# Feed-forward up-projection: deferred PSUM evacuation for group 0, look-ahead for the x sums, later operand preparation, and a longer in-order section

A Trainium2 kernel in Tile, reviewed for correctness before it was run.

## The reference

~~~python
import jax, jax.numpy as jnp
from jax import lax
import numpy as np
D_MODEL = 1024
BATCH = 1
SEQ = 1024
DEPTH = 1
N_ATT_HEADS = 8
ATT_HEAD_DIM = 64
ATT_WIDTH = N_ATT_HEADS * ATT_HEAD_DIM
KV_LATENT = 128
IDX_HEADS = 4
IDX_DIM = 64
TOPK_MAX = 256
Q_BLOCK = 128
N_MLP_GROUPS = 8
MLP_GROUP_DIM = 64
MLP_WIDTH = N_MLP_GROUPS * MLP_GROUP_DIM
CHUNK = 128
MIX_WIDTH = ATT_WIDTH + MLP_WIDTH
D_FF = 2816
DEEPNORM_ALPHA = float((2 * DEPTH) ** 0.25)
DEEPNORM_BETA = float((8 * DEPTH) ** -0.25)
LN_EPS = 1e-5
IN_COLS = ATT_WIDTH + KV_LATENT + IDX_HEADS * IDX_DIM + IDX_DIM + IDX_HEADS + 2 * MLP_WIDTH
SPLITS = tuple(np.cumsum([ATT_WIDTH, KV_LATENT, IDX_HEADS * IDX_DIM, IDX_DIM, IDX_HEADS]).tolist())
kernel_name = "hybrid_dsa_gmlp_macaron_deepnorm"
def _layernorm(x, g, b):
    xf = x.astype(jnp.float32)
    mu = jnp.mean(xf, axis=-1, keepdims=True)
    var = jnp.mean(jnp.square(xf - mu), axis=-1, keepdims=True)
    y = (xf - mu) * lax.rsqrt(var + LN_EPS)
    return (y * g.astype(jnp.float32) + b.astype(jnp.float32)).astype(x.dtype)
def _rmsnorm(x, g):
    xf = x.astype(jnp.float32)
    y = xf * lax.rsqrt(jnp.mean(jnp.square(xf), axis=-1, keepdims=True) + LN_EPS)
    return (y * g.astype(jnp.float32)).astype(x.dtype)
def _swiglu(x, w1, w3, w2):
    return (jax.nn.silu(x @ w1) * (x @ w3)) @ w2
def _sparse_attention(q, c, qi, ki, wi, w_uk, w_uv, topk):
    B, L = q.shape[0], q.shape[1]
    q_abs = jnp.einsum('blhd,hcd->blhc', q, w_uk) * (ATT_HEAD_DIM ** -0.5)
    wi_s = wi.astype(jnp.float32) * (IDX_HEADS ** -0.5)
    ki_f = ki.astype(jnp.float32)
    key_pos = jnp.arange(L)
    def block(i):
        start = i * Q_BLOCK
        qa = lax.dynamic_slice_in_dim(q_abs, start, Q_BLOCK, axis=1)
        qib = lax.dynamic_slice_in_dim(qi, start, Q_BLOCK, axis=1)
        wib = lax.dynamic_slice_in_dim(wi_s, start, Q_BLOCK, axis=1)
        t = start + jnp.arange(Q_BLOCK)
        causal = key_pos[None, :] <= t[:, None]
        logit = jnp.einsum('bqhd,bsd->bqhs', qib.astype(jnp.float32), ki_f) * (IDX_DIM ** -0.5)
        score = jnp.einsum('bqh,bqhs->bqs', wib, jax.nn.relu(logit))
        score = jnp.where(causal[None], score, -jnp.inf)
        _, sel = lax.top_k(score, topk)
        c_sel = jax.vmap(lambda cb, ib: cb[ib])(c, sel)
        valid = sel <= t[None, :, None]
        sc = jnp.einsum('bqhc,bqkc->bqhk', qa.astype(jnp.float32), c_sel.astype(jnp.float32))
        sc = jnp.where(valid[:, :, None, :], sc, -jnp.inf)
        p = jax.nn.softmax(sc, axis=-1).astype(c.dtype)
        o_lat = jnp.einsum('bqhk,bqkc->bqhc', p, c_sel)
        return jnp.einsum('bqhc,hcd->bqhd', o_lat, w_uv)
    out = lax.map(block, jnp.arange(L // Q_BLOCK))
    return out.transpose(1, 0, 2, 3, 4).reshape(B, L, ATT_WIDTH)
def _chunked_gmlp(z, gln_g, gln_b, ws, bs):
    B, L = z.shape[0], z.shape[1]
    z = jax.nn.gelu(z)
    u, v = jnp.split(z, 2, axis=-1)
    v = _layernorm(v, gln_g, gln_b)
    v = v.reshape(B, L // CHUNK, CHUNK, N_MLP_GROUPS, MLP_GROUP_DIM)
    tri = jnp.tril(jnp.ones((CHUNK, CHUNK), dtype=bool))
    ws_c = jnp.where(tri[None], ws, jnp.zeros_like(ws))
    sv = jnp.einsum('gts,bnsgd->bntgd', ws_c, v) + bs.T[None, None, :, :, None]
    return u * sv.reshape(B, L, MLP_WIDTH)
def _mixer(h, w_in, kv_norm_g, w_uk, w_uv, gln_g, gln_b, ws, bs, w_out, topk):
    B, L, _ = h.shape
    proj = h @ w_in
    q, c, qi, ki, wi, z = jnp.split(proj, SPLITS, axis=-1)
    q = q.reshape(B, L, N_ATT_HEADS, ATT_HEAD_DIM)
    c = _rmsnorm(c, kv_norm_g)
    qi = qi.reshape(B, L, IDX_HEADS, IDX_DIM)
    att = _sparse_attention(q, c, qi, ki, wi, w_uk, w_uv, topk)
    gm = _chunked_gmlp(z, gln_g, gln_b, ws, bs)
    return jnp.concatenate([att, gm], axis=-1) @ w_out
def setup_inputs(seed: int = 0) -> dict:
    key = jax.random.key(seed)
    ks = jax.random.split(key, 24)
    f32 = jnp.float32
    def nrm(k, shape, scale):
        return jax.random.normal(k, shape, f32) * scale
    def gain(k, shape):
        return 1.0 + 0.01 * jax.random.normal(k, shape, f32)
    L_ = DEPTH
    return {
        "x": jax.random.normal(ks[0], (BATCH, SEQ, D_MODEL), f32),
        "ffn1_w1": nrm(ks[1], (L_, D_MODEL, D_FF), D_MODEL ** -0.5),
        "ffn1_w3": nrm(ks[2], (L_, D_MODEL, D_FF), D_MODEL ** -0.5),
        "ffn1_w2": nrm(ks[3], (L_, D_FF, D_MODEL), DEEPNORM_BETA * D_FF ** -0.5),
        "ln1_g": gain(ks[4], (L_, D_MODEL)),
        "ln1_b": nrm(ks[5], (L_, D_MODEL), 0.01),
        "w_in": nrm(ks[6], (L_, D_MODEL, IN_COLS), D_MODEL ** -0.5),
        "kv_norm_g": gain(ks[7], (L_, KV_LATENT)),
        "w_uk": nrm(ks[8], (L_, N_ATT_HEADS, KV_LATENT, ATT_HEAD_DIM), KV_LATENT ** -0.5),
        "w_uv": nrm(ks[9], (L_, N_ATT_HEADS, KV_LATENT, ATT_HEAD_DIM), DEEPNORM_BETA * KV_LATENT ** -0.5),
        "gmlp_ln_g": gain(ks[10], (L_, MLP_WIDTH)),
        "gmlp_ln_b": nrm(ks[11], (L_, MLP_WIDTH), 0.01),
        "gmlp_ws": nrm(ks[12], (L_, N_MLP_GROUPS, CHUNK, CHUNK), 0.5 * CHUNK ** -0.5),
        "gmlp_bs": gain(ks[13], (L_, N_MLP_GROUPS, CHUNK)),
        "w_out": nrm(ks[14], (L_, MIX_WIDTH, D_MODEL), DEEPNORM_BETA * MIX_WIDTH ** -0.5),
        "ln2_g": gain(ks[15], (L_, D_MODEL)),
        "ln2_b": nrm(ks[16], (L_, D_MODEL), 0.01),
        "ffn2_w1": nrm(ks[17], (L_, D_MODEL, D_FF), D_MODEL ** -0.5),
        "ffn2_w3": nrm(ks[18], (L_, D_MODEL, D_FF), D_MODEL ** -0.5),
        "ffn2_w2": nrm(ks[19], (L_, D_FF, D_MODEL), DEEPNORM_BETA * D_FF ** -0.5),
        "ln3_g": gain(ks[20], (L_, D_MODEL)),
        "ln3_b": nrm(ks[21], (L_, D_MODEL), 0.01),
    }
def reference(x, ffn1_w1, ffn1_w3, ffn1_w2, ln1_g, ln1_b, w_in, kv_norm_g, w_uk, w_uv,
              gmlp_ln_g, gmlp_ln_b, gmlp_ws, gmlp_bs, w_out, ln2_g, ln2_b,
              ffn2_w1, ffn2_w3, ffn2_w2, ln3_g, ln3_b):
    L = x.shape[1]
    topk = min(TOPK_MAX, L // 4)
    for l in range(DEPTH):
        x = _layernorm(DEEPNORM_ALPHA * x + 0.5 * _swiglu(x, ffn1_w1[l], ffn1_w3[l], ffn1_w2[l]),
                       ln1_g[l], ln1_b[l])
        m = _mixer(x, w_in[l], kv_norm_g[l], w_uk[l], w_uv[l], gmlp_ln_g[l], gmlp_ln_b[l],
                   gmlp_ws[l], gmlp_bs[l], w_out[l], topk)
        x = _layernorm(DEEPNORM_ALPHA * x + m, ln2_g[l], ln2_b[l])
        x = _layernorm(DEEPNORM_ALPHA * x + 0.5 * _swiglu(x, ffn2_w1[l], ffn2_w3[l], ffn2_w2[l]),
                       ln3_g[l], ln3_b[l])
    return x
_first_inputs = setup_inputs
def setup_inputs(seed=0):
    import zlib
    import numpy as np
    out = dict(_first_inputs(seed))
    spreads = {}
    factors = {'ln1_g': 5.562,
     'ln1_b': 5.116,
     'kv_norm_g': 47.356,
     'gmlp_ln_g': 64.0,
     'gmlp_ln_b': 64.0,
     'gmlp_bs': 44.023,
     'ln2_g': 26.398,
     'ln2_b': 25.997,
     'ln3_g': 35.149,
     'ln3_b': 32.42}
    for name, (base, spread) in spreads.items():
        noise = np.random.default_rng([zlib.crc32(name.encode()), seed]).standard_normal(out[name].shape)
        drawn = base * np.exp(spread * noise) if base else spread * noise
        out[name] = __import__('jax').numpy.asarray(drawn.astype(out[name].dtype))
    for name, factor in factors.items():
        out[name] = (out[name] * factor).astype(out[name].dtype)
    return out
_narrow_inputs = setup_inputs
def setup_inputs(seed=0):
    out = dict(_narrow_inputs(seed))
    wider = {'gmlp_ln_g': 9.99,
     'gmlp_ln_b': 10.02,
     'gmlp_bs': 5.24,
     'ln2_g': 4.62,
     'ln2_b': 4.68,
     'ln3_g': 6.66,
     'ln3_b': 6.7}
    for name, times in wider.items():
        mean = out[name].mean()
        out[name] = (mean + times * (out[name] - mean)).astype(out[name].dtype)
    return out
_drawn_inputs = setup_inputs
def setup_inputs(seed=0):
    import zlib
    import numpy as np
    out = dict(_drawn_inputs(seed))
    spreads = {}
    factors = {}
    for name, (base, spread) in spreads.items():
        noise = np.random.default_rng([zlib.crc32(name.encode()), seed]).standard_normal(out[name].shape)
        drawn = base * np.exp(spread * noise) if base else spread * noise
        out[name] = __import__('jax').numpy.asarray(drawn.astype(out[name].dtype))
    for name, factor in factors.items():
        out[name] = (out[name] * factor).astype(out[name].dtype)
    return out
~~~

## The kernel before

This version passed the check below.

Parts that the change does not touch are left out, as marked.

~~~python
from contextlib import ExitStack
import concourse.bass as bass
import concourse.tile as tile
from concourse import mybir
from concourse.masks import make_identity
F32 = mybir.dt.float32
F32R = mybir.dt.float32r
I32 = mybir.dt.int32
BF16 = mybir.dt.bfloat16
I8 = mybir.dt.int8
AF = mybir.ActivationFunctionType
ALU = mybir.AluOpType
AX = mybir.AxisListType
PAR = {'NP': 21, 'NW': 2, 'NB': 15, 'P0': 3, 'B': [0, 0, 0, 0, 0, 0, 0, 2], 'C': [0, 1, 0, 0, 0, 0, 1, 0], 'Q': [6, 0, 0, 1], 'W': [1, 4, 1, 3, 3, 4, 0, 0], 'A': [3, 0, 4, 3, 2, 3, 0, 5, 2, 0, 3, 1, 0, 1, 0, 2], 'L': 3, 'PN': [1, 1, 1, 1], 'E': 4, 'O': [0, 1, 2, 3], 'AQ': 4, 'D4': 2, 'M7': 2, 'NK': [2, 4, 6, 8], 'AK': 5, 'TP': 0, 'CUT': [384, 0, 512, 256], 'LS': 12, 'LX': 5, 'LP': 5, 'LE': [0, 0, 1, 1, 1, 0, 1], 'SE': 0, 'TE': 1, 'HE': 0, 'W2S': 0, 'W2L': 0, 'HL': 0, 'CV': 1, 'WO': 11, 'S6': 1, 'WJ': 8, 'HJ': 8, 'EO': 1, 'EN': 1, 'PX': [1, 2, 2], 'SI': 1, 'FG': 6, 'XR': [0, 2, 0, 0, 0, 1, 0, 1], 'QA': [0, 0, 0, 1, 0, 0, 0, 1, 0, 1, 0, 0, 0, 0, 0, 0], 'HT': 3, 'KO': [7, 5, 4, 6], 'K1': [1, 1], 'K1B': [4], 'K2': [2], 'K2B': [], 'S1': 1, 'LG': [1, 1, 0, 0, 1, 0, 1, 1, 1, 1, 0, 1, 1, 1], 'XV': [0, 1, 1, 0, 0, 0, 1]}
P = 128
T = 1024
D = 1024
KD = D // P
NT = T // P
HALF = 512
DFF = 2816
NF = DFF // P
NH = 8
EPS = 1e-5
BIG = float(2 ** 100)
ALPHA = float(2 ** 0.25)
N_PAGES = PAR["NP"]
N_W = PAR["NW"]
N_BIG = PAR["NB"]
EARLY = 4
class Net:
    def __init__(self, ctx, nc, tc, ins, out):
        self.nc, self.tc, self.ins, self.out = nc, tc, ins, out
        pool = lambda name, **kw: ctx.enter_context(tc.tile_pool(name=name, **kw))
# ... lines 35 to 40 left out
        self.ident = self.const.tile([P, P], F32, tag="ident", name="ident")
        make_identity(nc, self.ident)
        self.mhalf = self.const.tile([P, NT], F32, tag="mhalf", name="mhalf")
        nc.gpsimd.memset(self.mhalf, -0.5)
    def large(self, s, shape, dt=F32R):
        return self.work.tile(list(shape), dt, tag="big", bufs=N_BIG, name=self.name(s))
# ... lines 47 to 49 left out
    def page(self, s, shape=(P, 1024), dt=F32):
        return self.work.tile(list(shape), dt, tag="page", bufs=N_PAGES, name=self.name(s))
# ... lines 52 to 54 left out
    def raw(self, s, shape=(P, 1024)):
        return self.work.tile(list(shape), F32, tag="w", bufs=N_W, name=self.name(s))
    def small(self, s, w):
        return self.work.tile([P, w], F32, tag=f"s{w}", bufs=16 if w == 1 else 6, name=self.name(s))
    def marks(self, engine, n):
        return self.work.tile([P, 1024], I8, tag=engine, bufs=1, name=self.name(engine))[:, :n]
    def bank(self, s):
        return self.psum.tile([P, HALF], F32, tag="one", bufs=4, name=self.name(s))
    def banks(self, s):
        return self.psum.tile([P, 2 * HALF], F32, tag="two", bufs=2, name=self.name(s))
    def split(self, src, hi, lo, eng=None):
        nc = self.nc
        nc.scalar.activation(hi, src, AF.Copy)
        (eng or nc.vector).tensor_tensor(lo, src, hi.bitcast(F32), ALU.subtract)
    def split_far(self, ps, hi, lo):
        nc = self.nc
# ... lines 71 to 73 left out
        nc.scalar.activation(hi, t, AF.Copy)
        nc.gpsimd.tensor_tensor(lo, t, hi.bitcast(F32), ALU.subtract)
    def load_w(self, src, s, shape=(P, 1024), eng=None, page=False):
        raw = self.raw(s, shape)
        self.nc.sync.dma_start(raw, src)
        if page:
            hi, lo = self.page(s + "h", shape, F32R), self.page(s + "l", shape, F32R)
        else:
            hi, lo = self.both(s, shape)
        self.split(raw, hi, lo, eng)
# ... lines 84 to 106 left out
    def layernorm(self, dst, src, g, b, cut=0):
# ... lines 108 to 118 left out
            V.scalar_tensor_tensor(nm, mv[:, 0:1], -1.0, rs, ALU.mult, ALU.mult)
            s = slice(0, cut)
            nc.scalar.activation(dst[:, s], src[:, s], AF.Identity, bias=nm, scale=rs)
            nc.gpsimd.tensor_tensor(dst[:, s], dst[:, s], g[:, s], ALU.mult)
            nc.gpsimd.tensor_tensor(dst[:, s], dst[:, s], b[:, s], ALU.add)
        s = slice(cut, n)
        V.scalar_tensor_tensor(dst[:, s], src[:, s], mv[:, 0:1], g[:, s], ALU.subtract, ALU.mult)
        V.scalar_tensor_tensor(dst[:, s], dst[:, s], rs, b[:, s], ALU.mult, ALU.add)
    def rows(self, name):
        src = self.ins[name]
        n = src.shape[-1]
        t = self.page(name, (P, n))
        self.nc.sync.dma_start(t, src.partition_broadcast(P))
        return t
    def to_act(self, t, src):
        if t % 4 == 0:
            self.new_act(t // 4)
        two = self.banks("tr") if t < 4 else None
        for q in range(2):
            ps = self.bank("tr") if t >= 4 else two[:, q * HALF : (q + 1) * HALF]
            for j in range(4):
                k = 4 * q + j
                self.nc.tensor.transpose(ps[:, j * P : (j + 1) * P], src[:, k * P : (k + 1) * P], self.ident)
            ps = ps.rearrange("p (k c) -> p k c", k=4)
            self.split(ps, *(y[:, t % 4] for y in self.act[t // 4, q]))
    def engine(self, n):
        return [self.nc.vector, self.nc.gpsimd][n]
    def parts(self, src, eng):
        hi, lo = (self.page(n, tuple(src.shape), F32R) for n in ("hi", "lo"))
        self.split(src, hi, lo, eng)
        return hi, lo
    def in_order(self, n=2):
        if n == 0:
            return ExitStack()
        return self.tc.manual_schedule(engines={mybir.EngineType.Activation, mybir.EngineType.DVE} if n == 2 else {mybir.EngineType.DVE})
    def x_block(self, n):
        if n not in self.x_blocks:
            self.x_blocks[n] = self.large("x", (P, 4, HALF), F32)
        return self.x_blocks[n]
    X_BLOCK = {1: 0, 2: 1, 3: 2, 5: 3, 6: 4, 7: 5, 4: 4}
    def x_sums(self, m, k):
        V = self.nc.vector
        block = lambda n: self.x_block(n)[:, k]
        if m == 6:
            V.tensor_tensor(block(3), block(5), block(0), ALU.subtract)
            V.tensor_tensor(block(4), block(2), block(3), ALU.subtract)
        if m == 7:
            V.tensor_tensor(block(5), block(2), block(5), ALU.subtract)
        if m == 4:
            V.tensor_tensor(block(4), block(1), block(4), ALU.subtract)
    def ffn(self, name, w13, w2, begin, meanwhile, load_acc, norm, after):
        nc, V = self.nc, self.nc.vector
        E = self.engine
        NG = NF // 2
        hid = self.dram.tile([NG, P, 7, HALF], F32, tag=name, name=name)
        spill = self.dram.tile([EARLY, P, 2, HALF], F32, tag=name + "_c1", name=name + "_c1")
        plan = [(g + e, m) for g in range(0, EARLY, 2) for m in (1, 2) for e in range(2)]
        plan += [(0, m) for m in (6, 5, 7, 3, 4)] + [(g, m) for g in range(1, EARLY) for m in (6, 7, 5, 4, 3)]
        plan += [(g, m) for g in range(EARLY, NG) for m in (1, 6, 2, 7, 5, 4, 3)]
        xplan = [(m, k) for m in (1, 2, 6, 5, 7, 3, 4) for k in range(4)]
        blocks, first_blocks, lefts, xs, sums, due = {}, {}, {}, {}, {}, []
        def left(n):
            for g, m in plan[len(lefts) : n]:
                if g < EARLY and m in (1, 2):
                    lefts[g, m] = self.parts(first_blocks[g, m], V)
                    continue
                a = blocks[g]
                if m == 6:
                    a[5] = self.page("S", (P, 2, HALF))
                    V.tensor_tensor(a[5], a[7], a[4], ALU.add)
                    a[6] = a[1]
                    V.tensor_tensor(a[7], a[1], a[7], ALU.subtract)
                    V.tensor_tensor(a[6], a[5], a[1], ALU.subtract)
                if m == (5 if g else 3):
                    V.tensor_tensor(a[2], a[2], a[6], ALU.subtract)
                    a[3] = a[2]
                lefts[g, m] = self.parts(a[m], E(PAR["LE"][m - 1] if g else 0))
        def halves(j):
            if j == 0:
                lefts[0, 1] = tuple(self.page(n, (P, 2, HALF), F32R) for n in ("hi", "lo"))
            self.split(first_blocks[0, 1][:, j], *(x[:, j] for x in lefts[0, 1]))
        def right(n):
            for m, k in xplan[len(xs) : n]:
                self.x_sums(m, k)
                if k % 2 == 0:
                    self.xp = self.large("xs", (P, 2, 2, HALF))
                xs[m, k] = self.xp[:, k % 2, 0], self.xp[:, k % 2, 1]
                self.split(self.x_block(self.X_BLOCK[m])[:, k], *xs[m, k])
        def product(g, m, ps, start=True):
            now = plan.index((g, m))
            for k in range(4):
                if now >= 2:
                    right(8 + 9 * (4 * (now - 2) + k + 1) // 16)
                left(now + (3 if now < 2 * EARLY else 1 + (k + PAR["LS"]) // 4))
                if k == 1:
                    for f in due:
                        f()
                    due.clear()
                w, x = lefts[g, m], xs[m, k]
                for j in range(2):
                    ks = slice(k * P, (k + 1) * P)
                    self.mm3(ps[:, j], (w[0][:, j, ks], w[1][:, j, ks]), x, start and k == 0, k == 3, m in (1, 2, 3, 5))
        def load(g, m, s=slice(0, 2), of=None):
            if of is None:
                a = blocks.setdefault(g, {}).setdefault(m, self.page("w13", (P, 2, HALF)))
            else:
                a = first_blocks.get((g, m))
                if a is None:
                    a = first_blocks[g, m] = self.page("w13", (P, 2, HALF))
            f, b = {1: (0, 0), 2: (0, 1), 7: (1, 0), 4: (1, 1)}[m]
            nc.sync.dma_start(a[:, s], w13[2 * g + f, b, :, s])
        pair = lambda: self.banks("ab").rearrange("p (j c) -> p j c", j=2)
        page = lambda s: self.page(s, (P, 2, HALF))
        def gated(t, c):
            nc.scalar.activation(t, c[:, 0], AF.Silu)
            V.tensor_tensor(t, t, c[:, 1], ALU.mult)
        def first(g, a):
            product(g, 1, a)
            c1 = page("c1")
            nc.scalar.activation(c1, a, AF.Copy)
            return c1
        def first_early(g, a):
            product(g, 1, a)
            c1 = sums[g] = page("c1")
            def keep():
                nc.scalar.activation(c1, a, AF.Copy)
                if g:
                    nc.scalar.dma_start(spill[g], c1)
            due.append(keep)
        def group(g, begun=None):
            if begun:
                h11 = begun
            else:
                a = pair()
                sums[g], h1 = first(g, a), page("h1")
                h11 = h1[:, 0]
            b = pair()
            product(g, 6, b)
            u2 = page("u2") if not begun or g == 0 else sums[g]
            V.tensor_tensor(u2, b, sums[g], ALU.add)
            if not begun:
                product(g, 2, a, start=False)
                gated(h11, a)
            h2 = page("h2")
            if g < NG - 1:
                if g + 1 < EARLY:
                    sums[g + 1] = page("u2")
                    nc.sync.dma_start(sums[g + 1], spill[g + 1])
                for m in (1, 2, 7, 4):
                    load(g + 1, m)
            u3, c = page("u3"), page("c22")
            if g == 0:
                a = pair()
                product(g, 5, a)
                V.tensor_tensor(c, a, u2, ALU.add)
                b = pair()
                product(g, 7, b)
                product(g, 3, a, start=False)
                V.tensor_tensor(c, b, c, ALU.add)
                gated(h2[:, 1], c)
                V.tensor_tensor(u3, b, u2, ALU.add)
            else:
                b = pair()
                product(g, 7, b)
                V.tensor_tensor(u3, b, u2, ALU.add)
                a = pair()
                product(g, 5, a)
                V.tensor_tensor(c, a, u3, ALU.add)
                gated(h2[:, 1], c)
            b = pair()
            product(g, 4, b)
            V.tensor_tensor(u3, b, u3, ALU.add)
            h12, s4 = (u3[:, 0], u3[:, 1]) if begun else (h1[:, 1], u3[:, 0])
            gated(h12, u3)
            if g:
                product(g, 3, a, start=False)
            V.tensor_tensor(u2, a, u2, ALU.add)
            gated(h2[:, 0], u2)
            e = E(PAR["HE"])
            s = c
            e.tensor_tensor(s[:, 0], h2[:, 0], h2[:, 1], ALU.add)
            e.tensor_tensor(s[:, 1], s[:, 0], h11, ALU.subtract)
            e.tensor_tensor(h2[:, 0], h11, h2[:, 0], ALU.subtract)
            e.tensor_tensor(s4, s[:, 1], h12, ALU.subtract)
            if begun:
                nc.sync.dma_start(hid[g, :, 0], h11)
                nc.sync.dma_start(hid[g, :, 1], h12)
            else:
                nc.sync.dma_start(hid[g, :, 0:2], h1)
            for i, t in enumerate((h2, s), 1):
                nc.sync.dma_start(hid[g, :, 2 * i : 2 * i + 2], t)
            nc.sync.dma_start(hid[g, :, 6], s4)
        load(0, 1, slice(0, 1), first_blocks)
        begin(0)
        load(0, 1, slice(1, 2), first_blocks)
        begin(1)
        load(1, 1, of=first_blocks)
        load(0, 2, of=first_blocks)
        begin(2)
        load(1, 2, of=first_blocks)
        begin(3)
        for g in range(2, EARLY, 2):
            for m in (1, 2):
                for e in range(2):
                    load(g + e, m, of=first_blocks)
        begun = []
        with self.in_order():
            halves(0)
            right(1)
            halves(1)
            right(4)
            left(3)
            right(8)
            for g in range(0, EARLY, 2):
                if g == EARLY - 2:
                    for m in (7, 4, 1, 2):
                        load(0, m)
                two = [pair() for _ in range(2)]
                hh = self.raw("hh", (P, 2, HALF))
                for e in range(2):
                    first_early(g + e, two[e])
                    if g == 0:
                        meanwhile(e)
                for e in range(2):
                    product(g + e, 2, two[e], start=False)
                    due.append(lambda e=e, two=two, hh=hh: gated(hh[:, e], two[e]))
                    begun.append(hh[:, e])
        for g in range(NG):
            group(g, *begun[g : g + 1])
        self.x_blocks = {}
        W = {}
        def load2(k):
            W[k] = self.large("w2", (P, 2, 2, HALF), F32)
            nc.sync.dma_start(W[k], w2[2 * k : 2 * k + 2].rearrange("f p (h c) -> p f h c", h=2))
        for k in range(NG):
            load2(k)
        def each(e, a, b, op):
            for x, y in zip(a, b):
                e.tensor_tensor(x, x, y, op)
        order2 = (1, 2, 6, 5, 3, 7, 4)
        plan2 = [(m, k) for m in order2[:5] for k in range(NG)]
        for k in range(NG + PAR["D4"]):
            if k < NG:
                plan2 += [(7, k), (40, k)]
            if k >= PAR["D4"]:
                plan2.append((4, k - PAR["D4"]))
        HID = {1: 0, 2: 1, 7: 2, 4: 3, 5: 4, 6: 5, 3: 6}
        raws, pieces, last = {}, {}, {}
        def weights(m, k):
            w = W[k]
            b11, b12, b21, b22 = w[:, 0, 0], w[:, 0, 1], w[:, 1, 0], w[:, 1, 1]
            e = E(PAR["W2S"])
            if m == 2:
                e.tensor_tensor(b11, b12, b11, ALU.subtract)
            if m == PAR["M7"]:
                e.tensor_tensor(b12, b22, b12, ALU.subtract)
            if m == 6:
                src = self.page("t2", (P, HALF))
                e.tensor_tensor(src, b22, b11, ALU.subtract)
                e.tensor_tensor(b21, src, b21, ALU.subtract)
                return src
            return {1: b11, 2: b21, 5: b11, 3: b22, 7: b12, 40: b21}[m]
        def prepare(n):
            for m, k in plan2[len(pieces) : n]:
                b = None
                slots = [W[k][:, i // 2, i % 2] for i in range(4)]
                if m == 40:
                    nc.sync.dma_start(slots[0], hid[k, :, HID[4]])
                    last[k] = self.large("last", (P, 4, HALF))
                    self.split(weights(m, k), last[k][:, 2], last[k][:, 3], E(PAR["W2L"]))
                    pieces[m, k] = None
                    continue
                if m == 4:
                    hi, lo, bh, bl = (last[k][:, i] for i in range(4))
                    self.split(slots[0], hi, lo, E(PAR["HL"]))
                    pieces[m, k] = (hi, lo), (bh, bl)
                    continue
                if k % 2 == 0:
                    two = min(2, NG - k)
                    r = self.raw("hid", (P, two, HALF))
                    nc.sync.dma_start(r, hid[k : k + two, :, HID[m]].rearrange("k p c -> p k c"))
                    raws[m] = r
                a = self.page("a", (P, 2, HALF), F32R)
                self.split(raws[m][:, k % 2], a[:, 0], a[:, 1], E(PAR["HL"]))
                b = self.page("b", (P, 2, HALF), F32R)
                self.split(weights(m, k), b[:, 0], b[:, 1], E(PAR["W2L"]))
                pieces[m, k] = (a[:, 0], a[:, 1]), (b[:, 0], b[:, 1])
        def tile2(m, k, j, ps):
            a, b = pieces[m, k]
            tl = slice(j * P, (j + 1) * P)
            self.mm3(ps[j], (a[0][:, tl], a[1][:, tl]), b, m in (1, 6, 5, 3) and k == 0, k == NG - 1, m != 6)
        def add2(dst, ps, f=0.5):
            V.scalar_tensor_tensor(dst, ps, f, dst, ALU.mult, ALU.add)
        for m in order2[:6]:
            if m in (1, 5):
                X = [self.bank("y") for _ in range(4)]
            if m in (6, 3):
                Y = [b[:, s] for b in (self.banks("z") for _ in range(2)) for s in (slice(0, HALF), slice(HALF, D))]
            ps = X if m in (1, 2, 5) else Y
            for k in range(NG):
                prepare(plan2.index((m, k)) + 1 + PAR["LP"])
                for j in range(4):
                    tile2(m, k, j, ps)
                if m == 1 and k == PAR["AQ"]:
                    acc = load_acc()
                    C11, C12 = ([acc[j][:, s] for j in range(4)] for s in (slice(0, HALF), slice(HALF, D)))
                    C21, C22 = ([acc[4 + j][:, s] for j in range(4)] for s in (slice(0, HALF), slice(HALF, D)))
                    each(E(PAR["CV"]), C21, C22, ALU.subtract)
                    each(E(PAR["CV"]), C22, C12, ALU.subtract)
                if m == 7 and k in PAR["NK"]:
                    t = PAR["NK"].index(k)
                    norm(t, acc[t])
            for j in range(4):
                add2({2: C11, 7: C22}.get(m, C12)[j], ps[j], -0.5 if m == 3 else 0.5)
            if m == 3:
                each(E(PAR["CV"]), C22, C12, ALU.add)
        each(E(PAR["CV"]), C21, C22, ALU.add)
        for j in range(4):
            for k in range(NG):
                prepare(plan2.index((4, k)) + 1 + PAR["LP"])
                tile2(4, k, j, X)
# ... lines 440 to 442 left out
            norm(4 + j, acc[4 + j])
        return [lambda t=t: after(t, acc[t]) for t in range(4, NT)]
    def load_x(self, n):
        src = self.ins["xT"].rearrange("(b k p) (h c) -> b h p k c", b=2, k=4, h=2)
# ... lines 447 to 451 left out
        }[n]:
            self.nc.sync.dma_start(self.x_block(i)[:, k], src[b, h, :, k])
    def to_x(self, t, src):
        h, cols = t // 4, slice((t % 4) * P, (t % 4) * P + P)
# ... lines 456 to 461 left out
    def load_acc(self, src):
        acc = []
        for t in range(NT):
            a = self.page("xacc")
            self.nc.sync.dma_start(a, src[t * P : (t + 1) * P, :])
            self.nc.scalar.activation(a, a, AF.Copy, scale=ALPHA)
            acc.append(a)
        return acc
    def mixer_consts(self):
        nc, ins = self.nc, self.ins
        c = self.const
        self.kvg = c.tile([P, P], F32, tag="kvg", name="kvg")
        nc.sync.dma_start(self.kvg, ins["kv_norm_g"].partition_broadcast(P))
        self.bs = c.tile([P, NH], F32, tag="bs", name="bs")
        nc.sync.dma_start(self.bs, ins["bsT"])
        self.wi = c.tile([P, NT, 4], F32, tag="wi", name="wi")
    def gate_consts(self):
        nc, ins = self.nc, self.ins
        raw = self.raw("ws", (P, NH, P))
        nc.sync.dma_start(raw, ins["wsT"])
        nc.gpsimd.affine_select(
            out=raw, in_=raw, pattern=[[0, NH], [1, P]], compare_op=ALU.is_ge, fill=0.0, base=0, channel_multiplier=-1
# ... lines 484 to 486 left out
        self.glg = self.page("glg", (P, 2, HALF))
        nc.sync.dma_start(self.glg[:, 0], ins["gmlp_ln_g"].partition_broadcast(P))
        nc.sync.dma_start(self.glg[:, 1], ins["gmlp_ln_b"].partition_broadcast(P))
    def w_uk(self):
        nc, ins = self.nc, self.ins
        raw = self.raw("wuk", (P, NH, P))
        nc.sync.dma_start(raw, ins["w_ukT"])
        nc.scalar.activation(raw, raw, AF.Copy, scale=0.125)
        self.wuk = self.both("wuk", (P, NH, P))
        self.split(raw, *self.wuk)
    def w_uv(self):
        nc = self.nc
        raw = self.raw("wuv", (P, 4, 2, 64))
        nc.sync.dma_start(raw, self.ins["w_uvT"])
        hi, lo = self.both("wuv", (P, 4, 2, P))
        nc.gpsimd.memset(hi.bitcast(F32), 0.0)
# ... lines 503 to 523 left out
    def stack(self, dst, ps, lo, s):
        nc = self.nc
        nc.scalar.activation(dst[0][:, s], ps, AF.Copy)
        nc.scalar.activation(dst[1][64:128, s], ps[64:128], AF.Copy)
        nc.vector.tensor_tensor(lo[:, s], ps, dst[0][:, s].bitcast(F32), ALU.subtract)
        for j in range(2):
            nc.gpsimd.dma_start(dst[j][64 - 64 * j : 128 - 64 * j, s], lo[64 * j : 64 * j + 64, s])
    def mm2(self, out, a, b, flip=False):
        for n, x in enumerate(b):
            l, r = (x, a) if flip else (a, x)
            self.nc.tensor.matmul(out, l, r, start=n == 0, stop=n == 1)
    def indexer_operands(self, tail, piece, early):
# ... lines 536 to 538 left out
        def project(i, w, t0, n):
            ps = self.proj_t(w, t0, n)
            s = slice(t0 * P, (t0 + n) * P)
            if i == 6:
                self.split(ps, self.ki[0][:, s], self.ki[1][:, s])
            else:
                self.stack(self.qi[2 * i - 8 : 2 * i - 6], ps, lo[i - 4], s)
        wk, w0 = self.load_t(6, PAR["TP"] > 0), self.load_t(4, PAR["TP"] > 1)
# ... lines 547 to 551 left out
        EO = PAR["EO"]
        if EO == 1:
            project(5, w1, 2, 2)
            early()
        for n, f in enumerate(tail):
            f()
            if EO == 2 and n == PAR["EN"]:
# ... lines 559 to 568 left out
        if EO == 0:
            early()
        for t, _ in enumerate(piece, 4):
            self.pump(PAR["P0"])
            if PAR["SI"]:
# ... lines 574 to 595 left out
    def chunks(s):
        return (1, max(s, 256)) if s <= HALF else (2, s // 2)
    def scores(self, i):
        nc = self.nc
# ... lines 600 to 603 left out
        for h in range(4):
# ... lines 605 to 612 left out
            if h == 0:
                nc.vector.tensor_scalar(dst, rl, wi, None, ALU.mult)
            else:
                nc.vector.scalar_tensor_tensor(dst, rl, wi, dst, ALU.mult, ALU.add)
        nc.gpsimd.affine_select(
            out=dst[:, i * P :], in_=dst[:, i * P :], pattern=[[-1, P]], compare_op=ALU.is_ge, fill=-3.0e38, base=0, channel_multiplier=1
        )
    def topk(self, blocks, plan):
        nc, V = self.nc, self.nc.vector
        w = len(blocks)
        n_act = max(plan(b) for b in range(32))
        lo = min(plan(b) for b in range(32))
        tag = f"tk{blocks[0]}"
        val, fa, fb, d, m, fn, need, *limits = (self.const.tile([P, w], F32, tag=f"{tag}{n}", name=f"{tag}{n}") for n in range(8 + n_act - lo))
        di, mi, fni = d.bitcast(I32), m.bitcast(I32), fn.bitcast(I32)
        for n, thr in zip(range(lo, n_act + 1), limits):
            for j, i in enumerate(blocks):
                nc.gpsimd.memset(thr[:, j : j + 1], float((i + 1) * P - (512 if j < n else 256)))
        def below(f, j):
            s = self.score[blocks[j]]
            V.tensor_scalar(self.marks("dve", s.shape[-1]), s, f, None, ALU.is_lt, ALU.add, accum_out=val[:, j : j + 1])
        def count(f, n):
            for j, i in enumerate(blocks):
                fj = 0.0 if f is None else f[:, j : j + 1]
                if j < n:
                    s = self.score[i]
                    out = self.marks("act", s.shape[-1])
                    nc.scalar.activation(out, s, AF.Sign, bias=fj, scale=-1.0, accum_out=val[:, j : j + 1])
                else:
                    below(fj, j)
            V.tensor_tensor(di, val, limits[n - lo], ALU.is_gt)
        count(None, plan(31))
        V.tensor_scalar(mi, di, -1.0, None, ALU.mult)
        V.tensor_scalar(fa.bitcast(I32), mi, 1 << 30, None, ALU.bitwise_xor)
        yield
        for b in range(30, -1, -1):
            V.tensor_scalar(fni, fa.bitcast(I32), (1 << b) >> 1, None, ALU.bitwise_xor)
            count(fa, plan(b))
            V.scalar_tensor_tensor(fb.bitcast(I32), di, b, fni, ALU.logical_shift_left, ALU.bitwise_xor)
            fa, fb = fb, fa
            yield
        if n_act:
# ... lines 655 to 660 left out
            if lo < n_act:
                V.tensor_scalar(val[:, :lo], val[:, :lo], -256.0, None, ALU.add)
                V.tensor_tensor(di[:, c], val[:, c], limits[0][:, c], ALU.is_le)
            else:
                V.tensor_scalar(val[:, c], val[:, c], -256.0, None, ALU.add)
                V.tensor_tensor(di[:, c], val[:, c], limits[0][:, c], ALU.is_le)
# ... lines 667 to 669 left out
            yield
        if 3 in blocks:
            b1, b2 = (self.page("bias", (P, 2048), BF16) for _ in range(2))
            self.bias.update({3: b1[:, :512], 4: b1[:, 512:1152], 5: b1[:, 1152:1920], 6: b2[:, :896], 7: b2[:, 896:1920]})
        for i in sorted(blocks):
            j = blocks.index(i)
            s = self.score[i]
            n = s.shape[-1]
            t = fa[:, j : j + 1]
            if PAR["FG"]:
                nc.scalar.activation(self.marks("act", n), s, AF.Sign, bias=t, scale=-1.0, accum_out=val[:, j : j + 1])
                V.tensor_scalar(val[:, j : j + 1], val[:, j : j + 1], -BIG / 2, BIG / 2 * (n - 512), ALU.mult, ALU.add)
            else:
                V.tensor_scalar(self.marks("dve", n), s, t, 256.0, ALU.is_gt, ALU.subtract, accum_out=need[:, j : j + 1])
                V.tensor_scalar(need[:, j : j + 1], need[:, j : j + 1], -BIG, None, ALU.mult)
            nc.gpsimd.tensor_scalar(self.bias[i], s, t, -BIG, ALU.is_lt, ALU.mult)
# ... lines 686 to 689 left out
            yield
            V.tensor_tensor_scan(rank, eq, eq, 0.0, ALU.add, ALU.min)
            if PAR["FG"]:
                V.scalar_tensor_tensor(need[:, j : j + 1], rank[:, n - 1 : n], 0.5, val[:, j : j + 1], ALU.mult, ALU.add)
# ... lines 694 to 714 left out
    def gate(self, vn):
        nc = self.nc
        for q in range(2):
            sv = self.page("sv", (P, 4, 256))
            for gg in range(4):
# ... lines 720 to 725 left out
                )
            self.sv.append(sv)
    def gated(self, t, ps, u0):
        nc = self.nc
        V = nc.gpsimd
# ... lines 731 to 738 left out
    def to_gmT(self, t, gm):
        nc = self.nc
        if t % 2 == 0:
            self.gmT.append((self.page("gmh", (P, 2, 4, P), F32R), self.page("gml", (P, 2, 4, P), F32R)))
        hi, lo = self.gmT[-1]
        pt = self.bank("tr")
# ... lines 745 to 749 left out
    def wout(self, wo, lhs, x, scale, far=0):
# ... lines 751 to 754 left out
        for mh in range(2):
# ... lines 756 to 759 left out
            if far:
                nc.scalar.activation(y[:, ms], ps, AF.Copy)
            else:
                nc.vector.scalar_tensor_tensor(x[:, ms], x[:, ms], scale, ps, ALU.mult, ALU.add)
        if far:
# ... lines 765 to 772 left out
    def q_abs(self, q):
        self.w_uk()
        for h in range(2):
            for head in range(NH):
                ps = self.bank("qa")
                self.mm2(ps, q[head][:, h * HALF : (h + 1) * HALF], [x[:, head] for x in self.wuk], True)
                if PAR["QA"][8 * h + head]:
                    self.split_far(ps, *self.act_cols(4 * h, 4, head))
                else:
                    self.split(ps.rearrange("p (t c) -> p t c", t=4), *self.act_cols(4 * h, 4, head))
    def softmax(self, i, head):
# ... lines 784 to 796 left out
        bv = self.bias[i].rearrange("p (j c) -> p j c", j=n)
        V.tensor_tensor_reduce(pv, view, bv, -1.0, 3.0e38, ALU.add, ALU.min, m)
        p = p[:, :s]
        nc.scalar.activation(p, p, AF.Exp, bias=m, scale=-1.0, accum_out=l)
# ... lines 801 to 803 left out
    def attend(self, i, hg, ps4, olat, pending):
        nc = self.nc
        o = self.bank("ol")
        for j in range(i + 1):
# ... lines 808 to 812 left out
            self.mm3(o, (self.c[0][:, j], self.c[1][:, j]), (pT[:, 0], pT[:, 1]), j == 0, j == i)
            if j == min(i, PAR["HJ"]) and pending:
                pending.pop(0)()
        o = o.rearrange("p (h c) -> p h c", h=4)
        self.split(o, olat[0][:, :, i % 2], olat[1][:, :, i % 2])
    def attention(self, x1, norm, after):
# ... lines 819 to 837 left out
        def finish(t):
            x = self.page("xr")
            nc.sync.dma_start(x, x1[t * P : (t + 1) * P, :])
            at, b = attT[t // 2], t % 2
            self.wout(wo, lambda k: (at[0][:, k, b], at[1][:, k, b]), x, 1.0)
            norm(t, x)
            later.append(lambda: after(t, x))
            if t >= 2:
                later.pop(0)()
        def complete(job):
            values(job)
            if job[2]:
                pending.append(lambda: heads(*job[:2]))
        prev, pending, wo = None, [], None
        for n, job in enumerate([(pair, hg, b) for pair in PAR["O"] for hg in range(2) for b in range(2)]):
            pair, hg, b = job
            while 2 * pair + b not in self.masked:
                self.pump(1)
            ready[job] = []
            for hh in range(4):
                ready[job].append(self.softmax(2 * pair + b, 4 * hg + hh))
            self.pump(PAR["A"][4 * pair + 2 * hg + b])
            if prev:
# ... lines 861 to 873 left out
    def mixer(self, x1, tail, norm, after):
# ... lines 875 to 886 left out
        b0 = self.const.tile([P, 896], BF16, tag="bias", name="bias")
# ... lines 888 to 894 left out
        def early():
            self.scores(2)
            self.scores(3)
            self.bg[:] = [self.topk([3, 2], lambda b: PAR["K1"][sum(b < x for x in PAR["K1B"])])]
        self.bg = []
        self.indexer_operands(tail, first(), early)
        if not PAR["SI"]:
            for i in (4, 5, 6, 7):
                self.scores(i)
        self.bg.append(self.topk(PAR["KO"], lambda b: PAR["K2"][sum(b < x for x in PAR["K2B"])]))
        u0 = self.page("u0", (P, NT, P))
        self.gate_consts()
# ... lines 907 to 915 left out
        for t, ps in self.piece(ins["w_inC"]):
            if t == 0:
                vn = self.gate_norm(1)
            gm.append(self.gated(t, ps, u0))
            if t:
                self.to_gmT(t - 1, gm[t - 1])
# ... lines 922 to 930 left out
        for t in range(NT):
            x = self.page("xr")
            nc.sync.dma_start(x, x1[t * P : (t + 1) * P, :])
            hi, lo = self.gmT[t // 2]
            self.wout(wo, lambda k: (hi[:, t % 2, k], lo[:, t % 2, k]), x, ALPHA, PAR["XR"][t])
            nc.sync.dma_start(x1[t * P : (t + 1) * P, :], x)
            self.pump(PAR["W"][t])
        for j in range(2, 4):
# ... lines 939 to 947 left out
    def run(self):
        nc, ins = self.nc, self.ins
        x1 = self.dram.tile([T, D], F32, tag="x1", name="x1_spill")
        x2 = self.dram.tile([T, D], F32, tag="x2", name="x2_spill")
        gb = {}
        def normed(n, dst):
            def norm(t, x):
                if n not in gb:
                    gb[n] = self.rows(f"ln{n}_g"), self.rows(f"ln{n}_b")
                last = n == 3 and t == NT - 1
                cut = PAR["CUT"][3] if last else PAR["CUT"][n - 1]
                self.layernorm(x, x, *gb[n], cut)
                for s in (slice(0, cut), slice(cut, D)) if last else (slice(0, D),):
                    nc.sync.dma_start(dst[t * P : (t + 1) * P, s], x[:, s])
            return norm
        nothing = lambda n: None
        tail = self.ffn("f1", ins["ffn1_w13"], ins["ffn1_w2"], self.load_x, nothing, lambda: self.load_acc(ins["x"]), normed(1, x1), self.to_act)
        tail = self.mixer(x1, tail, normed(2, x2), self.to_x)
        def rest(n):
            tail[n]()
        self.ffn("f2", ins["ffn2_w13"], ins["ffn2_w2"], nothing, rest, lambda: self.load_acc(x2), normed(3, self.out[0]), lambda t, x: None)
def layouts(i):
    import numpy as np
# ... lines 971 to 980 left out
    w = i["w_in"][0]
    cols = lambda lo, n: w[:, lo : lo + n]
    q, lat, qi, ki, wi, u, v = (cols(o, n) for o, n in ((0, 512), (512, 128), (640, 256), (896, 64), (960, 4), (964, 512), (1476, 512)))
    wt = np.concatenate([q, qi, ki, ki], 1)
# ... lines 985 to 996 left out
def program(nc, shapes):
    ins = {n: nc.dram_tensor(f"in_{n}_dram", s, F32, kind="ExternalInput").ap() for n, s in shapes.items()}
    out = nc.dram_tensor("out_0_dram", (1, T, D), F32, kind="ExternalOutput").ap()
# ... lines 1000 to 1011 left out
~~~

## The change

The change aims to keep TensorE fed at the start of each feed-forward block. Group 0 now runs inside the section where ScalarE and VectorE follow program order. Its PSUM evacuations go into `due`, so they are issued one product later, behind operand preparation that is already under way. The right-operand splits start one product later and the x sums run one step ahead of them. The last x load is placed between the weight loads.

~~~diff
--- before.py
+++ after.py
@@ -175,9 +175,9 @@
         plan = [(g + e, m) for g in range(0, EARLY, 2) for m in (1, 2) for e in range(2)]
         plan += [(0, m) for m in (6, 5, 7, 3, 4)] + [(g, m) for g in range(1, EARLY) for m in (6, 7, 5, 4, 3)]
         plan += [(g, m) for g in range(EARLY, NG) for m in (1, 6, 2, 7, 5, 4, 3)]
         xplan = [(m, k) for m in (1, 2, 6, 5, 7, 3, 4) for k in range(4)]
-        blocks, first_blocks, lefts, xs, sums, due = {}, {}, {}, {}, {}, []
+        blocks, first_blocks, lefts, xs, sums, due, summed = {}, {}, {}, {}, {}, [], []
         def left(n):
             for g, m in plan[len(lefts) : n]:
                 if g < EARLY and m in (1, 2):
                     lefts[g, m] = self.parts(first_blocks[g, m], V)
@@ -197,24 +197,28 @@
             if j == 0:
                 lefts[0, 1] = tuple(self.page(n, (P, 2, HALF), F32R) for n in ("hi", "lo"))
             self.split(first_blocks[0, 1][:, j], *(x[:, j] for x in lefts[0, 1]))
         def right(n):
-            for m, k in xplan[len(xs) : n]:
-                self.x_sums(m, k)
+            for i in range(len(xs), min(n, len(xplan))):
+                m, k = xplan[i]
+                for q in xplan[len(summed) : i + 2 if n > 8 else i + 1]:
+                    self.x_sums(*q)
+                    summed.append(q)
                 if k % 2 == 0:
                     self.xp = self.large("xs", (P, 2, 2, HALF))
                 xs[m, k] = self.xp[:, k % 2, 0], self.xp[:, k % 2, 1]
                 self.split(self.x_block(self.X_BLOCK[m])[:, k], *xs[m, k])
         def product(g, m, ps, start=True):
             now = plan.index((g, m))
             for k in range(4):
-                if now >= 2:
-                    right(8 + 9 * (4 * (now - 2) + k + 1) // 16)
-                left(now + (3 if now < 2 * EARLY else 1 + (k + PAR["LS"]) // 4))
+                if now >= 3:
+                    right(8 + 9 * (4 * (now - 3) + k + 1) // 16)
                 if k == 1:
                     for f in due:
                         f()
                     due.clear()
+                if k or now > 2 * EARLY + 4:
+                    left(now + (3 if now < 2 * EARLY else 1 + (k + PAR["LS"]) // 4))
                 w, x = lefts[g, m], xs[m, k]
                 for j in range(2):
                     ks = slice(k * P, (k + 1) * P)
                     self.mm3(ps[:, j], (w[0][:, j, ks], w[1][:, j, ks]), x, start and k == 0, k == 3, m in (1, 2, 3, 5))
@@ -245,8 +249,9 @@
                 if g:
                     nc.scalar.dma_start(spill[g], c1)
             due.append(keep)
         def group(g, begun=None):
+            then = due.append if g == 0 else lambda f: f()
             if begun:
                 h11 = begun
             else:
                 a = pair()
@@ -254,9 +259,9 @@
                 h11 = h1[:, 0]
             b = pair()
             product(g, 6, b)
             u2 = page("u2") if not begun or g == 0 else sums[g]
-            V.tensor_tensor(u2, b, sums[g], ALU.add)
+            then(lambda b=b: V.tensor_tensor(u2, b, sums[g], ALU.add))
             if not begun:
                 product(g, 2, a, start=False)
                 gated(h11, a)
             h2 = page("h2")
@@ -269,15 +274,21 @@
             u3, c = page("u3"), page("c22")
             if g == 0:
                 a = pair()
                 product(g, 5, a)
-                V.tensor_tensor(c, a, u2, ALU.add)
+                then(lambda: V.tensor_tensor(c, a, u2, ALU.add))
                 b = pair()
                 product(g, 7, b)
+                def out7(b=b):
+                    V.tensor_tensor(c, b, c, ALU.add)
+                    V.tensor_tensor(u3, b, u2, ALU.add)
+                    gated(h2[:, 1], c)
+                then(out7)
                 product(g, 3, a, start=False)
-                V.tensor_tensor(c, b, c, ALU.add)
-                gated(h2[:, 1], c)
-                V.tensor_tensor(u3, b, u2, ALU.add)
+                def out3():
+                    V.tensor_tensor(u2, a, u2, ALU.add)
+                    gated(h2[:, 0], u2)
+                then(out3)
             else:
                 b = pair()
                 product(g, 7, b)
                 V.tensor_tensor(u3, b, u2, ALU.add)
@@ -286,42 +297,45 @@
                 V.tensor_tensor(c, a, u3, ALU.add)
                 gated(h2[:, 1], c)
             b = pair()
             product(g, 4, b)
-            V.tensor_tensor(u3, b, u3, ALU.add)
             h12, s4 = (u3[:, 0], u3[:, 1]) if begun else (h1[:, 1], u3[:, 0])
-            gated(h12, u3)
+            def out4():
+                V.tensor_tensor(u3, b, u3, ALU.add)
+                gated(h12, u3)
+            then(out4)
             if g:
                 product(g, 3, a, start=False)
-            V.tensor_tensor(u2, a, u2, ALU.add)
-            gated(h2[:, 0], u2)
-            e = E(PAR["HE"])
-            s = c
-            e.tensor_tensor(s[:, 0], h2[:, 0], h2[:, 1], ALU.add)
-            e.tensor_tensor(s[:, 1], s[:, 0], h11, ALU.subtract)
-            e.tensor_tensor(h2[:, 0], h11, h2[:, 0], ALU.subtract)
-            e.tensor_tensor(s4, s[:, 1], h12, ALU.subtract)
-            if begun:
-                nc.sync.dma_start(hid[g, :, 0], h11)
-                nc.sync.dma_start(hid[g, :, 1], h12)
-            else:
-                nc.sync.dma_start(hid[g, :, 0:2], h1)
-            for i, t in enumerate((h2, s), 1):
-                nc.sync.dma_start(hid[g, :, 2 * i : 2 * i + 2], t)
-            nc.sync.dma_start(hid[g, :, 6], s4)
+                V.tensor_tensor(u2, a, u2, ALU.add)
+                gated(h2[:, 0], u2)
+            def out():
+                e = E(PAR["HE"])
+                s = c
+                e.tensor_tensor(s[:, 0], h2[:, 0], h2[:, 1], ALU.add)
+                e.tensor_tensor(s[:, 1], s[:, 0], h11, ALU.subtract)
+                e.tensor_tensor(h2[:, 0], h11, h2[:, 0], ALU.subtract)
+                e.tensor_tensor(s4, s[:, 1], h12, ALU.subtract)
+                if begun:
+                    nc.sync.dma_start(hid[g, :, 0], h11)
+                    nc.sync.dma_start(hid[g, :, 1], h12)
+                else:
+                    nc.sync.dma_start(hid[g, :, 0:2], h1)
+                for i, t in enumerate((h2, s), 1):
+                    nc.sync.dma_start(hid[g, :, 2 * i : 2 * i + 2], t)
+                nc.sync.dma_start(hid[g, :, 6], s4)
+            then(out)
         load(0, 1, slice(0, 1), first_blocks)
         begin(0)
         load(0, 1, slice(1, 2), first_blocks)
         begin(1)
         load(1, 1, of=first_blocks)
         load(0, 2, of=first_blocks)
         begin(2)
         load(1, 2, of=first_blocks)
-        begin(3)
-        for g in range(2, EARLY, 2):
-            for m in (1, 2):
-                for e in range(2):
-                    load(g + e, m, of=first_blocks)
+        for g, m in plan[4 : 2 * EARLY]:
+            if (g, m) == (2, 2):
+                begin(3)
+            load(g, m, of=first_blocks)
         begun = []
         with self.in_order():
             halves(0)
             right(1)
@@ -342,9 +356,10 @@
                 for e in range(2):
                     product(g + e, 2, two[e], start=False)
                     due.append(lambda e=e, two=two, hh=hh: gated(hh[:, e], two[e]))
                     begun.append(hh[:, e])
-        for g in range(NG):
+            group(0, begun[0])
+        for g in range(1, NG):
             group(g, *begun[g : g + 1])
         self.x_blocks = {}
         W = {}
         def load2(k):
~~~

## The check

The check is the build for the chip, then a run in the instruction-level simulator with its race detector on. The run must end, and the outputs must be finite and agree with the reference within bounds. The ways it can end:

A. it passes
B. a data race: two accesses to the same memory (SBUF, PSUM or DRAM) that nothing orders, a PSUM bank conflict among them
C. a semaphore race: a wait that different increments can meet, or an increment or clear that is not ordered with a wait and can change what the wait sees
D. deadlock or hang: instructions wait on each other for ever, whether the build finds the cycle, the simulator stops, or the run times out
E. NaN or inf turns up in an output or on the way
F. wrong values: finite, but they differ from the reference by more than the check allows
G. a read of memory that was never written or still holds another tile's data, or an access out of bounds
H. the build refuses the kernel: no space, an operand or instruction that the hardware rules do not allow, or a check of the builder such as low-precision accumulation
I. the chip stops the program with an error

## The review, before the run

The main risk is a slot deadlock. `group(0, begun[0])` now sits under `in_order()`, so ScalarE and VectorE can no longer reorder around a missing slot. Every constraint follows program order, so it is enough that each tag's live tiles, counted in program order, fit its slots.

**Tag `big` (15 slots), the tightest place.** Four x blocks are loaded, and `x_sums(6, …)` adds blocks 3 and 4. The 14 `xs` tiles live through all groups.
- At `(5,2)`: blocks 1 to 5 and 8 xs make 13.
- At `(7,2)`: block 3 is dead, so 4 + 10 = 14.
- At `(3,2)`: blocks 1, 2 and 4 and 12 xs make 15.
- At `(4,0)`: blocks 1 and 4 and 13 xs make 15.
- At `(4,2)`: the look-ahead slice `i + 2 if n > 8` has already issued `x_sums(4,3)`, so block 1 is dead. Block 4 and 14 xs make 15.

With the old one-at-a-time sums this last step would need 16. The old code reached it outside the ordered section, where VectorE could run the last sum early. The new code fits exactly.

**Look-ahead values.** `x_sums(7,0)` now precedes the split of `(5,3)`; it writes block 5, while that split reads block 3. `x_sums(4,0)` precedes the split of `(3,3)`; it writes block 4, whose m=6 splits are long done. `x_sums(6,0)` first runs in product 3 at k=1. That is after `begin(3)` in f1 and after both `meanwhile` calls in f2.

**PSUM tag `two` (2 slots).**
- `b` of m=6 takes the slot freed by `gated` in product 7. The other early pair is freed at k=1 of product 8.
- `a` of m=5 then enters. The u2 sum frees the first `b` at k=1 of product 9.
- `b` of m=7 enters beside `a`, and `out7` frees it at k=1 of product 11.
- `b` of m=4 enters beside `a`, and `out3` frees `a` at k=1 of product 12.
- Group 1's m=6 pair enters while `out4` is pending and flushes at its own k=1.

There are never three live.

**Accumulation on `a`.** `c = a + u2` must read before `product(g, 3, a, start=False)`. It flushes in product m=7, one product earlier. The full `a` is read by `out3` in product m=4. Tile orders both hazards.

**Closures.** The u2 lambda and `out7` bind `b=b`. `out4` uses the late `b`, which is not rebound after m=4. `a` is bound once for group 0. `u2` changes in `out3` only after `c` and `u3` have read it. `out` and `out4` flush in product (1,6), so no callback is left over.

**Tag `page` (21 slots).** The early section peaks at 13 in f1. In f2 up to two `xr` tail pages add to that. The peak in group 0 is 18, at `left(15)`: sums, the remaining group 1 blocks and S, u2, c, u3, h2, and the operand pairs for (0,3), (0,4), (1,6) and (1,7).

**Tag `w` (2 slots).** Two `hh` tiles, and no other raw tile before `prepare`.

**Operands present at k=0.** `left` is skipped at k=0 up to product 12. The initial `left(3)`, then `now+3` and `now+4`, always leave `lefts` ahead. `blocks[1]` is loaded before product 9, and (1,6) is prepared in product 10.

**Right operands.** `right` at k=0 reaches 19, 22, 24, 26 and 28 for products 8 to 12. The needs at the last k are 12, 16, 20, 24 and 28. `min(n, len(xplan))` bounds the index later.

**Loads.** `plan[4 : 2 * EARLY]` gives the old order (2,1), (3,1), (2,2), (3,2). All eight loads and `begin(3)` still precede their use.

**Numerics, shapes, DRAM.** The arithmetic and operand order are unchanged. `hid[0]` and `spill` are tracked DRAM tiles.

Least trust: the `big` count, with no slot to spare.

Chances: A 88, B 1, C 1, D 5, E 0.5, F 2, G 1, H 1, I 0.5.
Forecast: A.

## The result

The version passed the check. It also gave the right result on a Trainium2 chip.

## An earlier try

An earlier version of this change read memory that it had not written, or went out of bounds:

~~~text
RuntimeError: Attempt to read data for sbuf tensor x_1698_9836 (id: 1335) accessed memory that's potentially conflicting with
  - p_1512_8898 (line 46, 
~~~

From that version to this one:

~~~diff
--- before.py
+++ after.py
@@ -170,19 +170,19 @@
         nc, V = self.nc, self.nc.vector
         E = self.engine
         NG = NF // 2
         hid = self.dram.tile([NG, P, 7, HALF], F32, tag=name, name=name)
         spill = self.dram.tile([EARLY, P, 2, HALF], F32, tag=name + "_c1", name=name + "_c1")
         plan = [(g + e, m) for g in range(0, EARLY, 2) for m in (1, 2) for e in range(2)]
         plan += [(0, m) for m in (6, 5, 7, 3, 4)] + [(g, m) for g in range(1, EARLY) for m in (6, 7, 5, 4, 3)]
         plan += [(g, m) for g in range(EARLY, NG) for m in (1, 6, 2, 7, 5, 4, 3)]
         xplan = [(m, k) for m in (1, 2, 6, 5, 7, 3, 4) for k in range(4)]
-        blocks, first_blocks, lefts, xs, sums, due = {}, {}, {}, {}, {}, []
+        blocks, first_blocks, lefts, xs, sums, due, summed = {}, {}, {}, {}, {}, [], []
         def left(n):
             for g, m in plan[len(lefts) : n]:
                 if g < EARLY and m in (1, 2):
                     lefts[g, m] = self.parts(first_blocks[g, m], V)
                     continue
                 a = blocks[g]
                 if m == 6:
                     a[5] = self.page("S", (P, 2, HALF))
                     V.tensor_tensor(a[5], a[7], a[4], ALU.add)
@@ -194,20 +194,21 @@
                     a[3] = a[2]
                 lefts[g, m] = self.parts(a[m], E(PAR["LE"][m - 1] if g else 0))
         def halves(j):
             if j == 0:
                 lefts[0, 1] = tuple(self.page(n, (P, 2, HALF), F32R) for n in ("hi", "lo"))
             self.split(first_blocks[0, 1][:, j], *(x[:, j] for x in lefts[0, 1]))
         def right(n):
             for i in range(len(xs), min(n, len(xplan))):
                 m, k = xplan[i]
-                for q in xplan[(i + 1 if i else 0) : i + 2]:
+                for q in xplan[len(summed) : i + 2 if n > 8 else i + 1]:
                     self.x_sums(*q)
+                    summed.append(q)
                 if k % 2 == 0:
                     self.xp = self.large("xs", (P, 2, 2, HALF))
                 xs[m, k] = self.xp[:, k % 2, 0], self.xp[:, k % 2, 1]
                 self.split(self.x_block(self.X_BLOCK[m])[:, k], *xs[m, k])
         def product(g, m, ps, start=True):
             now = plan.index((g, m))
             for k in range(4):
                 if now >= 3:
                     right(8 + 9 * (4 * (now - 3) + k + 1) // 16)
~~~

## Which parts matter

Each of these was run through the same check:

- the change without its part at lines 201 to 212 (from `for m, k in xplan[len(xs) : n]:`) of the kernel before: deadlocked ("DeadlockException: Deadlock detected! / Tile hid_372_2904 (needed by I-2905, InstDMACopy from kernel.py::412) is waiting for a slot of tag 'w' of pool 'work' (bufs=2); all of that tag's slots are held by hh_25_152, hh_44_298. / Tile ab_87_619 (needed by I-625, InstMatmult from kernel.py::87) is waiting for a slot of tag 'two' of pool 'psum' (bufs=2); all of that tag's slots are held by ab_76_507, ab_80_546.")
- the change without its part at lines 273 to 310 (from `V.tensor_tensor(c, a, u2, ALU.add)`) of the kernel before: passed the check

## Why

**The tag `big` is the tightest place, and the look-ahead of the x sums makes it fit.** By count, at `(4,2)`, index 26 of `xplan`, 14 `xs` tiles must be live together with x block 4. Block 1 is read last by `x_sums(4,3)`: `V.tensor_tensor(block(4), block(1), block(4), ALU.subtract)`. In the new `right`, the slice `xplan[len(summed) : i + 2 if n > 8 else i + 1]` at i=26 issues that sum before `self.xp = self.large("xs", …)`. Block 1 can then go, and 1 + 14 = 15 = `NB`.

With the old loop the sum comes at i=27, after the tile is needed. Then 2 + 14 = 16. Outside the ordered section VectorE could run the later sum first; inside `in_order()` it cannot.

**The run without lines 201 to 212 deadlocked, as that count predicts.** Counting tile names on from `hh_44` through the old pacing gives `ab_76` as group 0's m=5 pair, `ab_80` as its m=7 pair and `ab_87` as its m=4 pair. It gives `xs_84` as the tile for `(4,2)`, asked for in product 10 at k=1.

In code order the m=5 and m=7 pairs come first and the m=4 pair last. `ab_80` is released by `out7`, flushed at k=1 of product 11, before the first matmul into `ab_87`. That release never came. Since `ab_80` did get a slot, the m=6 pair had been released, so VectorE had passed the u2 sum at k=1 of product 9.

The stall therefore lies between those two flushes, where `xs_84` stands. `ab_76` adds nothing to this: it is held until `out3`, flushed in product 12, whichever step between the two flushes stalled.

The wait of `hid_372` on `w` looks like a consequence. It comes after all the groups, and both `hh` tiles are used in earlier ones.

**The gate `n > 8` keeps the look-ahead from running too soon.** The earlier try used `xplan[(i + 1 if i else 0) : i + 2]`, so `right(8)` at i=7 already issued `x_sums(6,0)`. In f1 that is harmless, because every `begin` call stands before the ordered section. In f2 the last columns of the x blocks come from `rest`, called through `meanwhile(e)` after product 0 and after product 1, both later than `right(8)`.

The tool text fits: an `x` tile was read while its bytes still belonged to a `p` tile from line 46, the allocator of `large`. Now the prelude's `right(1)`, `right(4)` and `right(8)` never look ahead. `x_sums(6,0)` first runs in product 3 at k=1, after both `meanwhile` calls. `summed` lets the slice catch up there without skipping a sum.

**Deferral in group 0 keeps the order of reads.** `c = a + u2` is flushed in product 10, before `product(g, 3, a, start=False)` adds to `a` in product 11. `out7` reads `u2` before `out3` rewrites it. `b=b` fixes the pair for the u2 sum and `out7`; without it `out7`, flushed before `b` is rebound, would still see the m=7 pair, but the u2 sum is likewise flushed before the m=7 pair is taken, so the binding is a safeguard. The version with lines 273 to 310 restored also passed, so deferring those steps is not what makes the kernel correct.

**Not settled.** The deadlock text as printed names no `big` tile; that link is a count. The left-out part bundles the look-ahead, the later pacing and the later `left`, and none was run alone. Parts of `load_x` and `to_x` and most of `mixer` are left out, so which columns `rest` writes is inferred. Moving `begin(3)` was not run separately.

## On a chip

A simulator pass alone leaves open what depends on real timing and on real PSUM state, such as VectorE reading `a` between m=5 and `product(g, 3, a, start=False)`; the Trainium skill's page "PSUM — Partial Sum Buffer" says a synchronised read in the middle of an accumulation group is allowed. Here the version also gave the right result on a Trainium2 chip, which covers that run; how often it was run is not shown.

## The review in hindsight

The forecast was right. The step that decided it was the count on `big`: "Block 4 and 14 xs make 15", with the remark "With the old one-at-a-time sums this last step would need 16." The run with the old loop put back deadlocked, and the tile names place the stall in a stretch that contains the request for that sixteenth tile.

The review also closed the fault of the earlier try without knowing of it: "`x_sums(6,0)` first runs in product 3 at k=1. That is after `begin(3)` in f1 and after both `meanwhile` calls in f2." It named `big` as the place of least trust, which the deadlock bears out.

One small gap: it did not say that `n > 8` is the token that keeps `right(8)` in the prelude from issuing `x_sums(6,0)`, so a reader could miss how close the look-ahead is to an unwritten block.

## What to carry to other kernels

When work moves into a section where engines keep program order, recount every slot-limited tag in that order; a count that fitted only because an engine could run a later release first becomes a deadlock. When a producer step is moved ahead of its consumer, check its first trip against every place that fills its inputs, in each call of the shared function: here f1 had its loads before the section and f2, as far as the printed code shows, filled the last columns of the blocks inside it. A deadlock report may name only tiles downstream of the stall, so use which slots were released and which were not to bracket where the engine stopped.
